# A change to a kernel

A Trainium2 kernel in Tile for eight cores. Each change is traced through the code before it is run; then its result is given, and at the end why.

## The inputs

From the reference program:

~~~python
D_MODEL = 1024
BATCH = 1
SEQ = 512
DEPTH = 2
GRID_W = 64
CTX_LEN = 256
N_MIXERS = 2
BLOCK = 128
WINDOW = 128
HEAD_DIM = 64
A_HEADS = D_MODEL // HEAD_DIM
A_KV_HEADS = max(1, A_HEADS // 8)
B_HEADS = D_MODEL // (2 * HEAD_DIM)
D_FF = 4 * D_MODEL
N_MOD = 6
ROPE_BASE = 10000.0
LN_EPS = 1e-5
SUBLN_EPS = 1e-5
NEG_INF = -1e30
DEEPNORM_ALPHA = (2 * DEPTH) ** 0.25
DEEPNORM_BETA = (8 * DEPTH) ** -0.25
N_A_LAYERS = (DEPTH + 1) // 2
N_B_LAYERS = DEPTH // 2
kernel_name = 'hybrid_swa_sink_diffattn_dit_block'
_drawn_inputs = setup_float32
def setup_float32(seed: int = 0) -> dict:
    key = jax.random.key(0)
    ks = jax.random.split(key, 32)
    D = D_MODEL
    f32 = jnp.float32
    def nrm(k, shape, fan_in, gain=1.0):
        return jax.random.normal(k, shape, f32) * (gain * fan_in ** -0.5)
    def small(k, shape, s):
        return jax.random.normal(k, shape, f32) * s
    return {
        'x': jax.random.normal(ks[0], (BATCH, SEQ, D), f32),
        'c': jax.random.normal(ks[1], (BATCH, D), f32),
        'ctx': jax.random.normal(ks[2], (BATCH, CTX_LEN, D), f32),
        'c_ctx': jax.random.normal(ks[3], (D,), f32),
        'w_ada': nrm(ks[4], (DEPTH, D, N_MOD * D), D, 0.5),
        'b_ada': small(ks[5], (DEPTH, N_MOD * D), 0.02),
        'ln1_g': 1.0 + small(ks[6], (DEPTH, D), 0.05),
        'ln1_b': small(ks[7], (DEPTH, D), 0.02),
        'ln2_g': 1.0 + small(ks[8], (DEPTH, D), 0.05),
        'ln2_b': small(ks[9], (DEPTH, D), 0.02),
        'a_wq': nrm(ks[10], (N_A_LAYERS, D, A_HEADS * HEAD_DIM), D),
        'a_wk': nrm(ks[11], (N_A_LAYERS, D, A_KV_HEADS * HEAD_DIM), D),
        'a_wv': nrm(ks[12], (N_A_LAYERS, D, A_KV_HEADS * HEAD_DIM), D),
        'a_wo': nrm(ks[13], (N_A_LAYERS, A_HEADS * HEAD_DIM, D), A_HEADS * HEAD_DIM, DEEPNORM_BETA),
        'a_sink': small(ks[14], (N_A_LAYERS, A_HEADS), 1.0),
        'b_wq': nrm(ks[15], (N_B_LAYERS, D, B_HEADS * 2 * HEAD_DIM), D),
        'b_wk': nrm(ks[16], (N_B_LAYERS, D, B_HEADS * 2 * HEAD_DIM), D),
        'b_wv': nrm(ks[17], (N_B_LAYERS, D, B_HEADS * 2 * HEAD_DIM), D),
        'b_wo': nrm(ks[18], (N_B_LAYERS, B_HEADS * 2 * HEAD_DIM, D), B_HEADS * 2 * HEAD_DIM, DEEPNORM_BETA),
        'b_lq1': small(ks[19], (N_B_LAYERS, HEAD_DIM), 0.1),
        'b_lk1': small(ks[20], (N_B_LAYERS, HEAD_DIM), 0.1),
        'b_lq2': small(ks[21], (N_B_LAYERS, HEAD_DIM), 0.1),
        'b_lk2': small(ks[22], (N_B_LAYERS, HEAD_DIM), 0.1),
        'b_subln_g': 1.0 + small(ks[23], (N_B_LAYERS, 2 * HEAD_DIM), 0.05),
        'mlp_w1': nrm(ks[24], (DEPTH, D, D_FF), D),
        'mlp_w2': nrm(ks[25], (DEPTH, D_FF, D), D_FF, DEEPNORM_BETA),
    }
def setup_float32(seed=0):
    import zlib
    import numpy as np
    out = dict(_drawn_inputs(seed))
    spreads = {}
    factors = {'ctx': 2.971,
     'b_ada': 3.228,
     'a_wq': 5.559,
     'a_wk': 5.555,
     'a_sink': 8.0,
     'b_lq1': 8.0,
     'b_lk1': 8.0,
     'b_lq2': 8.0,
     'b_lk2': 8.0,
     'b_subln_g': 8.0}
    for name, (base, spread) in spreads.items():
        noise = np.random.default_rng([zlib.crc32(name.encode()), seed]).standard_normal(out[name].shape)
        drawn = base * np.exp(spread * noise) if base else spread * noise
        out[name] = __import__('jax').numpy.asarray(drawn.astype(out[name].dtype))
    for name, factor in factors.items():
        out[name] = (out[name] * factor).astype(out[name].dtype)
    return out
def setup_inputs():
    return {k: jnp.asarray(v).astype(jnp.bfloat16) for k, v in setup_float32(0).items()}
~~~

## The kernel

This version passes the check below. Parts that the changes do not touch are left out, as marked.

~~~python
import math
import ml_dtypes
import numpy as np
import concourse.bass as bass
from concourse import mybir
from concourse.libnrt import (
    PhysicalAddress,
    get_dma_mask_from_physical,
    logical_to_physical_core_id,
)
BF = mybir.dt.bfloat16
F32 = mybir.dt.float32
ALU = mybir.AluOpType
ACT = mybir.ActivationFunctionType
AX = mybir.AxisListType
# ... lines 16 to 21 left out
KT = 8
TX = 64
TC = 32
T = TX + TC
# ... lines 26 to 33 left out
def _core_table():
# ... lines 35 to 41 left out
    for r in range(8):
        ws = 128 * (r // 4)
        win = slice(ws, ws + 384)
        own = slice(64 * r, 64 * r + 64)
# ... lines 46 to 75 left out
def kernel(tc, ins, outs):
    nc = tc.nc
    ins = {k: v[tuple(slice(None) for _ in v.shape)] for k, v in ins.items()}
    out = outs[0]
    core_tab = nc.inline_tensor(_core_table(), name="core_tab")
    shared_tab = nc.inline_tensor(_shared_table(), name="shared_tab")
    sink_tab = nc.inline_tensor(_sink_table(), name="sink_tab")
    with (
# ... lines 84 to 86 left out
        tc.psum_pool(name="pm", bufs=4) as pm,
        tc.psum_pool(name="pS", bufs=2) as pS,
    ):
        phase0 = tc.sbuf_pool(name="p0", bufs=1)
        p0 = phase0.__enter__()
        pid = nc.sync.partition_id()
        def mm_bank():
            return pm.tile([128, 512], F32, name="mm")
        def mm_bank_bf():
            return pm.tile([128, 1024], BF, name="mmb", tag="mm")
        c2 = p0.tile([128, 2], BF, name="c2")
# ... lines 98 to 134 stand in the diff
                ins_.ins,
                dep.ins.name,
                mybir.DependencyInfo(mybir.DependencyClass.Sync, mybir.DependencyReason.DATA),
                reason="load order",
            )
        def stream(dst, src, gate=None):
            d = nc.sync.dma_start(out=dst, in_=src)
            if len(issued) >= 4:
                after(d, issued[-4])
            if gate is not None:
                after(d, gate)
            issued.append(d)
        def load_w(src, gate=None):
            w = wp.tile([128, KT, 1024], BF, name="w", tag="w")
            v = src.rearrange("(k p) n -> p k n", p=128)
# ... lines 150 to 213 stand in the diff
            return vT[:, 16 * i + 8 * l : 16 * i + 8 * l + 8]
        xT = p0.tile([128, KT, 640], BF, name="xT")
        oT = p0.tile([128, KT, T], BF, name="oTown")
        def transpose_rows(src, dst, n, eng):
            ps = mm_bank_bf()
            v = ps[:, 0 : 8 * n].rearrange("p (k t) -> p k t", k=8)
            for k in range(8):
                nc.tensor.transpose(v[:, k, :], src[:, k * 128 : k * 128 + 128], ident[0:n, 0:n])
            if eng == 0:
                nc.vector.tensor_copy(dst, v)
            else:
                nc.scalar.copy(dst, v)
        for t in range(2):
            transpose_rows(xr_c[:, t, :], xT[:, :, t * 128 : t * 128 + 128], 128, t % 2)
# ... lines 228 to 240 stand in the diff
        for t in range(2):
            nc.vector.tensor_tensor(out=lp[:, t], in0=lqk[:, 2 * t], in1=lqk[:, 2 * t + 1], op=ALU.mult)
        nc.vector.tensor_reduce(out=ls[:], in_=lp[:], axis=AX.X, op=ALU.add)
        nc.scalar.activation(out=ls[:], in_=ls[:], func=ACT.Exp)
        nc.vector.tensor_tensor(out=nlam[:], in0=ls[:, 1:2], in1=ls[:, 0:1], op=ALU.subtract)
        nc.vector.tensor_scalar(out=nlam[:], in0=nlam[:], scalar1=-LAM_INIT, scalar2=None, op0=ALU.add)
        A0 = p0.tile([128, 8, 2], F32, name="A0")
        nc.vector.tensor_scalar(out=A0[:], in0=mod(0, 1), scalar1=1.0, scalar2=None, op0=ALU.add)
        sh0 = mod(0, 0)
        hT = xT
        hO = p0.tile([128, KT, T], BF, name="hO")
        def modulate(dst, src, k, j, eng=None):
            (eng or nc.vector).tensor_scalar(
                out=dst, in0=src, scalar1=A0[:, k, j : j + 1], scalar2=sh0[:, k, j : j + 1], op0=ALU.mult, op1=ALU.add
            )
# ... lines 256 to 263 stand in the diff
        kT = p0.tile([128, 640], BF, name="kT")
        ps_c, ps_w = mm_bank(), mm_bank()
        for k in range(KT):
            nc.tensor.matmul(ps_c[:, 0:256], wkv[:, 0, k, :], hT[:, k, 0:256], start=k == 0, stop=k == KT - 1)
            nc.tensor.matmul(ps_w[:, 0:384], wkv[:, 0, k, :], hT[:, k, 256:640], start=k == 0, stop=k == KT - 1)
        kraw = p0.tile([128, 384], BF, name="kraw")
        nc.vector.tensor_copy(kT[:, 0:256], ps_c[:, 0:256])
        nc.vector.tensor_copy(kraw[:], ps_w[:, 0:384])
        ps = mm_bank()
        nc.tensor.matmul(ps[:, 0:384], perm, kraw[:], start=True, stop=True)
        krs = p0.tile([128, 384], BF, name="krs")
        nc.vector.tensor_tensor(out=krs[:], in0=ps[:, 0:384], in1=sinw, op=ALU.mult)
        nc.vector.tensor_tensor(out=kraw[:], in0=kraw[:], in1=cosw, op=ALU.mult)
        nc.vector.tensor_tensor(out=kT[:, 256:640], in0=kraw[:], in1=krs[:], op=ALU.add)
        kX = p0.tile([128, 640], BF, name="kX")
        for lo, hi in ((0, 256), (256, 640)):
# ... lines 280 to 299 stand in the diff
            nc.tensor.matmul(v, perm, raw, start=True, stop=True)
            rs = wk.tile([128, 8, ncol], BF, name="rs")
            rc = wk.tile([128, 8, ncol], BF, name="rc")
            cb = coso.unsqueeze(1).to_broadcast([128, 8, ncol])
            sbb = sino.unsqueeze(1).to_broadcast([128, 8, ncol])
            nc.vector.tensor_tensor(out=rs[:], in0=v, in1=sbb, op=ALU.mult)
            nc.vector.tensor_tensor(out=rc[:], in0=raw, in1=cb, op=ALU.mult)
            nc.vector.tensor_tensor(out=dst, in0=rs[:], in1=rc[:], op=ALU.add)
        qraw = p0.tile([128, 8, TX], BF, name="qraw")
        qx = p0.tile([128, 8, TX], BF, name="qx")
        qc = p0.tile([128, 8, TC], BF, name="qc")
        for b in range(2):
            ps = mm_bank()
            v = ps[:, 0:384].rearrange("p (i t) -> p i t", i=4)
            for i in range(4):
                ii = 4 * b + i
# ... lines 316 to 386 stand in the diff
            nc.gpsimd.tensor_copy(t[:, :, 2:3], v2[:, :, 1:2])
            return t
        def bc(v3, n3):
            return v3[:, :, 0:n3].unsqueeze(3).to_broadcast([128, 8, n3, 32])
        def ln_affine(name, gl, bl, sc, sh, tn):
            A = sb.tile([128, 8, 2], F32, name=name + "A")
            B = sb.tile([128, 8, 2], F32, name=name + "B")
            nc.gpsimd.tensor_scalar(out=A[:], in0=sc, scalar1=1.0, scalar2=None, op0=ALU.add)
            nc.gpsimd.tensor_tensor(out=B[:], in0=A[:], in1=bl.unsqueeze(2).to_broadcast([128, 8, 2]), op=ALU.mult)
            nc.gpsimd.tensor_tensor(out=B[:], in0=B[:], in1=sh, op=ALU.add)
            nc.gpsimd.tensor_tensor(out=A[:], in0=A[:], in1=gl.unsqueeze(2).to_broadcast([128, 8, 2]), op=ALU.mult)
# ... lines 398 to 405 left out
        def res_affine(name, gl, bl):
            A = sb.tile([128, 8, 1], F32, name=name + "A")
            B = sb.tile([128, 8, 1], F32, name=name + "B")
            nc.gpsimd.tensor_scalar(out=A[:, :, 0], in0=gl, scalar1=ALPHA, scalar2=None, op0=ALU.mult)
            nc.gpsimd.tensor_scalar(out=B[:, :, 0], in0=bl, scalar1=ALPHA, scalar2=None, op0=ALU.mult)
            return A, B
        def add_residual(banks, gate3, xa, y, t):
            tmp = wk.tile([128, 8, t], F32, name="artmp")
            for b in range(2):
# ... lines 415 to 421 stand in the diff
                in0=banks[b][:, 0 : 4 * t].rearrange("p (m a u) -> p m a u", m=4, u=32),
                in1=bc(gate3, t // 32)[:, 4 * b : 4 * b + 4],
                op=ALU.mult,
            )
        def layer_norm_n(y, t):
            ps = mm_bank()
            for a in range(2):
                for k in range(KT):
                    nc.tensor.matmul(
                        ps[0:t, 2 * a : 2 + a], y[:, k, a, :], avg[:, 0 : 2 - a], start=k == 0, stop=k == KT - 1
                    )
            s = wk.tile([128, 4], F32, name="lns")
            rstd = wk.tile([128, 1], F32, name="lnr")
            nc.vector.tensor_copy(s[0:t, 0:2], ps[0:t, 0:2])
            nc.vector.tensor_scalar(out=s[0:t, 2:3], in0=ps[0:t, 2:3], scalar1=EPS, scalar2=None, op0=ALU.add)
# ... lines 437 to 443 stand in the diff
            )
            nc.vector.tensor_scalar(
                out=dg[0:t, 1],
                in0=ident[0:t, 0:t],
                scalar1=rstd[0:t, :],
                scalar2=s[0:t, 1:2],
                op0=ALU.mult,
                op1=ALU.mult,
            )
            pb = mm_bank()
# ... lines 454 to 474 left out
        def send(cc, dst, src, slot, sem):
            inc = 0
            for arm in tc.SwitchCoreId([POOL], n=128):
# ... lines 478 to 481 left out
                cc.remote_dma(dst, src, remote_sem=sem, pid=pa.pnc, routing_id=pa.rid, dma_engine_mask=mask_)
            return inc
        def proj(w_of, rhs, t):
            banks = [mm_bank(), mm_bank()]
            for b in range(2):
                for m in range(4):
                    mm = 4 * b + m
                    for k in range(KT):
                        nc.tensor.matmul(
                            banks[b][:, m * t : (m + 1) * t],
                            w_of[:, k, mm * 128 : mm * 128 + 128],
                            rhs[:, k, :],
                            start=k == 0,
# ... lines 495 to 501 stand in the diff
            own = None
            with tc.collective(replica_groups=GROUPS, shared_outs=[h2[:], rcv[:]], sems=7) as cc:
                pinc = cc.remote_sem_update_broadcast(cc.sems[6]).ins.remote_sem_inc()
                incs = [send(cc, h2[:, s], h2[:, 0], s, cc.sems[s - 1]) for s in (1, 2, 3)]
                for s in range(4):
                    if s:
                        cc.wait_inc(cc.sems[s - 1], incs[s - 1], acquire=[h2[:, s]])
                    for f4 in range(2):
                        ps = mm_bank()
# ... lines 511 to 517 stand in the diff
                                    start=k == 0,
                                    stop=k == KT - 1,
                                )
                        r = wk.tile([128, 4 * t], BF, name="relu", bufs=2)
                        nc.scalar.activation(out=r[:], in_=ps[:, 0 : 4 * t], func=ACT.Relu)
                        nc.vector.tensor_tensor(
                            out=u[:, s, f4 * 4 : f4 * 4 + 4, :].rearrange("p f t -> p (f t)"),
                            in0=r[:],
# ... lines 526 to 531 stand in the diff
                    if s:
                        for b in range(2):
                            gated(snd[:, s - 1, 4 * b : 4 * b + 4], banks, gate3, b, t)
                        rincs.append(send(cc, rcv[:, s - 1], snd[:, s - 1], s, cc.sems[2 + s]))
                    else:
                        own = banks
                for s in (1, 2, 3):
                    cc.wait_inc(cc.sems[2 + s], rincs[s - 1], acquire=[rcv[:, s - 1]])
                cc.wait_inc(cc.sems[6], pinc, acquire=[rcv[:]])
            for s in range(3):
                nc.vector.tensor_tensor(out=acc, in0=acc, in1=rcv[:, s], op=ALU.add)
            return own
# ... lines 544 to 548 left out
        g2 = tri(mod(0, 5), "g2_0")
        banks = proj(wo0, attT, T)
        y = sb.tile([128, 8, 2, T], BF, name="y0", tag="y", bufs=2)
        add_residual(banks, g1, xa[:], y, T)
        phase0.__exit__(None, None, None)
        phase1 = tc.sbuf_pool(name="p1", bufs=1, reuse_waits="tile")
        p1 = phase1.__enter__()
        n = layer_norm_n(y, T)
        h2 = p1.tile([128, 4, 8, T], BF, name="h2_0", tag="h2")
# ... lines 558 to 566 stand in the diff
        h1 = p1.tile([128, 8, T], BF, name="h1")
        affine(h1[:], n, A2, B2, T)
        xa2 = p1.tile([128, 8, TX], BF, name="xa2")
        nx = p1.tile([128, 8, TX], BF, name="nx")
        nc.gpsimd.tensor_copy(nx[:], n[:, :, 0:TX])
        affine1(xa2[:], nx, R2[0], R2[1], TX, nc.gpsimd)
        def alltoall(dst, src):
            with tc.collective(replica_groups=GROUPS, shared_outs=[dst], sems=1) as cc:
                inc = cc.remote_dma_broadcast_einops(dst, src, remote_sem=cc.sems[0], rearrange="R p S f -> S p R f")
                cc.wait_inc(cc.sems[0], inc, acquire=[dst])
# ... lines 577 to 579 left out
        banks = proj(wk1, h1, T)
# ... lines 581 to 588 left out
        for b in range(2):
            ps = mm_bank()
            for k in range(KT):
                nc.tensor.matmul(
                    ps[0:96, :], h1[:, k, :], wv1[:, k, 512 * b : 512 * b + 512], start=k == 0, stop=k == KT - 1
                )
            nc.scalar.copy(v1s[:, 4 * b : 4 * b + 4, :].rearrange("p s e -> p (s e)"), ps[0:96, :])
        alltoall(v1[:], v1s[:])
        q1raw = p1.tile([128, 8, TX], BF, name="q1raw")
        q1s = p1.tile([128, 8, TX], BF, name="q1s")
# ... lines 599 to 606 stand in the diff
        a1s = p1.tile([128, 8, TX], BF, name="a1s")
        a1 = p1.tile([128, 8, TX], BF, name="a1")
        q1f = q1[:].rearrange("p r t -> p (r t)")
# ... lines 610 to 631 stand in the diff
                    out=P[:].rearrange("p (a b) -> p a b", a=2),
# ... lines 633 to 649 stand in the diff
                ptv = pt[0:96, :].rearrange("p (r q) -> p r q", r=4)
                for r in range(4):
                    rr = 4 * hf + r
                    for t in range(2):
                        nc.tensor.matmul(
                            ptv[:, r, :], Ps[t][:, rr * 96 : rr * 96 + 96], dg[:, t], start=t == 0, stop=t == 1
                        )
                (nc.vector.tensor_copy if hf else nc.scalar.copy)(AT[:, 4 * hf : 4 * hf + 4, :], ptv)
# ... lines 658 to 671 stand in the diff
                out=a1s[:, 2 * b : 2 * b + 2, :].rearrange("p r t -> p (r t)"),
                in0=pt[:, 0:128],
                scalar1=sg[:],
# ... lines 675 to 680 stand in the diff
        R1 = res_affine("l1s", lnv(0, 1), lnv(1, 1))
        g2 = tri(mod(1, 5), "g2_1")
        banks = proj(wo1, a1, TX)
        y = sb.tile([128, 8, 2, TX], BF, name="y3", tag="y", bufs=2)
        add_residual(banks, g1, xa2[:], y, TX)
        n = layer_norm_n(y, TX)
        h2 = p1.tile([128, 4, 8, TX], BF, name="h2_1", tag="h2")
        affine(h2[:, 0], n, A1, B1, TX)
        xa3 = p1.tile([128, 8, TX], BF, name="xa3")
        affine1(xa3[:], n, R1[0], R1[1], TX, nc.gpsimd)
        own = mlp(1, h2, w1b, w2b, g2, xa3[:], TX)
# ... lines 692 to 700 left out
        pt = mm_bank_bf()
# ... lines 702 to 706 left out
        with tc.collective(replica_groups=GROUPS, shared_outs=[full[:]], sems=1) as cc:
            inc = cc.remote_dma_broadcast_einops(full[:], fr[:], remote_sem=cc.sems[0], repeat="R p f -> S p R f")
# ... lines 709 to 711 left out
~~~

## The check

Each version is built for the chip and then run in the instruction-level simulator with its race detector on. The run must end, and the outputs must be finite and agree with the reference within bounds. A version can fail by a data race, a semaphore race, a deadlock, NaN or inf, wrong values, a read of memory that it has not written, or a refusal by the build. The simulator fills memory that was never written with NaN and refuses most reads of bytes that still belong to an earlier tile. Tile gives a tile its slot at its first write; tiles of one tag take their slots in the order in which the code first writes them, while other ready work may be reordered; a deadlock over slots is found when the kernel is built.

## Change 1, to the kernel above

~~~diff
--- before.py
+++ after.py
@@ -98,37 +98,45 @@
         nc.scalar.dma_start(out=c2[:, 0:1], in_=ins["c"].rearrange("o p -> p o"), allow_slow_non_contiguous=True)
         nc.scalar.dma_start(out=c2[:, 1:2], in_=ins["c_ctx"].unsqueeze(1), allow_slow_non_contiguous=True)
         ada = [wp.tile([128, 6144], BF, name="ada0", tag="w")]
-        mhalf = sb.tile([128, T], F32, name="mhalf")
+        nc.sync.dma_start(out=ada[0][:, 0:2048], in_=ins["w_ada"][0, :, 0:2048])
+        vr = p0.tile([128, 2, 128], BF, name="vr")
+        tab = sb.tile([128, 640], BF, name="tab")
+        ident, avg, perm, swap, ones = (tab[:, 128 * i : 128 * i + 128] for i in range(5))
+        nc.scalar.dma_start(out=tab[:], in_=shared_tab[:, :])
+        nc.scalar.dma_start(out=vr[0:96, 0, :], in_=ins["b_ada"].rearrange("l (r p) -> (l r) p", p=128))
+        mhalf = sb.tile([128, 1], F32, name="mhalf")
         nc.vector.memset(mhalf[:], -0.5)
-        nc.sync.dma_start(out=ada[0][:, 0:2048], in_=ins["w_ada"][0, :, 0:2048])
-        tab = sb.tile([128, 640], BF, name="tab")
-        nc.scalar.dma_start(out=tab[:], in_=shared_tab[:, :])
-        ident, avg, perm, swap, ones = (tab[:, 128 * i : 128 * i + 128] for i in range(5))
+        cf = p0.tile([128, 2], F32, name="cf")
+        ce = p0.tile([128, 2], F32, name="ce")
+        scb = sb.tile([128, 2], BF, name="scb")
+        nc.vector.tensor_scalar(out=ce[:], in0=c2[:], scalar1=-80.0, scalar2=None, op0=ALU.max)
+        nc.scalar.activation(out=ce[:], in_=ce[:], func=ACT.Exp, scale=-1.0)
+        nc.vector.tensor_scalar(out=ce[:], in0=ce[:], scalar1=1.0, scalar2=None, op0=ALU.add)
+        nc.vector.reciprocal(out=cf[:], in_=ce[:])
+        nc.vector.tensor_tensor(out=scb[:], in0=cf[:], in1=c2[:], op=ALU.mult)
         xr = wp.tile([128, 6, 1024], BF, name="xr", tag="w")
         xr_c, xr_w, xr_o = xr[:, 0:2], xr[:, 2:5], xr[:, 5]
         nc.sync.dma_start(out=xr_c, in_=ins["ctx"][0].rearrange("(t p) d -> p t d", p=128))
         nc.sync.dma_start(
             out=xr_w, in_=ins["x"][0, bass.ds((pid // 4) * 128, 384), :].rearrange("(t p) d -> p t d", p=128)
         )
+        wkv = p0.tile([128, 2, KT, 128], BF, name="wkv")
+        nc.sync.dma_start(out=wkv[:, 0], in_=ins["a_wk"][0].rearrange("(k p) n -> p k n", p=128))
         nc.sync.dma_start(out=xr_o[0:64, :], in_=ins["x"][0, bass.ds(pid * 64, 64), :])
         nc.sync.dma_start(out=xr_o[64:96, :], in_=ins["ctx"][0, bass.ds(pid * 32, 32), :])
         ctab = sb.tile([128, 1280], BF, name="ctab")
         nc.sync.dma_start(out=ctab[:], in_=core_tab[bass.ds(pid * 128, 128), :])
-        vr = p0.tile([128, 2, 128], BF, name="vr")
-        nc.scalar.dma_start(out=vr[0:96, 0, :], in_=ins["b_ada"].rearrange("l (r p) -> (l r) p", p=128))
+        nc.sync.dma_start(out=wkv[:, 1], in_=ins["a_wv"][0].rearrange("(k p) n -> p k n", p=128))
         for i, n in enumerate(("ln1_g", "ln1_b", "ln2_g", "ln2_b")):
-            nc.scalar.dma_start(out=vr[16 * i : 16 * i + 16, 1, :], in_=ins[n].rearrange("l (r p) -> (l r) p", p=128))
-        nc.scalar.dma_start(out=vr[64:65, 1, :], in_=ins["b_subln_g"])
+            nc.gpsimd.dma_start(out=vr[16 * i : 16 * i + 16, 1, :], in_=ins[n].rearrange("l (r p) -> (l r) p", p=128))
+        nc.gpsimd.dma_start(out=vr[64:65, 1, :], in_=ins["b_subln_g"])
         stab = p0.tile([16, 268], BF, name="stab")
-        nc.scalar.dma_start(out=stab[:], in_=sink_tab[:, :])
+        nc.gpsimd.dma_start(out=stab[:], in_=sink_tab[:, :])
         sinkc = p0.tile([16, 1], BF, name="sinkc")
-        nc.scalar.dma_start(out=sinkc[:], in_=ins["a_sink"].rearrange("o h -> h o"), allow_slow_non_contiguous=True)
+        nc.gpsimd.dma_start(out=sinkc[:], in_=ins["a_sink"].rearrange("o h -> h o"), allow_slow_non_contiguous=True)
         lqk = p0.tile([128, 4, 64], BF, name="lqk")
         for i, n in enumerate(("b_lq1", "b_lk1", "b_lq2", "b_lk2")):
-            nc.scalar.dma_start(out=lqk[:, i, :], in_=ins[n][0].partition_broadcast(128))
-        wkv = p0.tile([128, 2, KT, 128], BF, name="wkv")
-        nc.sync.dma_start(out=wkv[:, 0], in_=ins["a_wk"][0].rearrange("(k p) n -> p k n", p=128))
-        nc.sync.dma_start(out=wkv[:, 1], in_=ins["a_wv"][0].rearrange("(k p) n -> p k n", p=128))
+            nc.gpsimd.dma_start(out=lqk[:, i, :], in_=ins[n][0].partition_broadcast(128))
         issued = []
         def after(ins_, dep):
             tc.add_manual_dep(
@@ -150,64 +158,59 @@
             for k in range(0, KT, 2):
                 stream(w[:, k : k + 2, :], v[:, k : k + 2, :], gate)
             return w
-        cf = p0.tile([128, 2], F32, name="cf")
-        ce = p0.tile([128, 2], F32, name="ce")
-        scb = sb.tile([128, 2], BF, name="scb")
-        nc.vector.tensor_scalar(out=ce[:], in0=c2[:], scalar1=-80.0, scalar2=None, op0=ALU.max)
-        nc.scalar.activation(out=ce[:], in_=ce[:], func=ACT.Exp, scale=-1.0)
-        nc.vector.tensor_scalar(out=ce[:], in0=ce[:], scalar1=1.0, scalar2=None, op0=ALU.add)
-        nc.vector.reciprocal(out=cf[:], in_=ce[:])
-        nc.vector.tensor_tensor(out=scb[:], in0=cf[:], in1=c2[:], op=ALU.mult)
         mods = sb.tile([128, 2, 48, 2], F32, name="mods")
         bT = sb.tile([128, 96], F32, name="bT")
         vT = sb.tile([128, 65], F32, name="vT")
-        def mod_chunks(l, lo, hi):
-            n = (hi - lo) * 2
+        def mod_chunks(parts):
+            n = 2 * sum(hi - lo for _, lo, hi in parts)
             ps = mm_bank()
-            for ch in range(lo, hi):
-                o = (ch - lo) * 2
-                nc.tensor.matmul(ps[:, o : o + 2], ada[l][:, ch * 128 : ch * 128 + 128], scb[:], start=True, stop=True)
-            mine = sb.tile([128, n], F32, name=f"mm{l}_{lo}")
-            ev = sb.tile([128, 8, n], F32, name=f"me{l}_{lo}")
+            o = 0
+            for l, lo, hi in parts:
+                for ch in range(lo, hi):
+                    nc.tensor.matmul(
+                        ps[:, o : o + 2], ada[l][:, ch * 128 : ch * 128 + 128], scb[:], start=True, stop=True
+                    )
+                    o += 2
+            mine = p0.tile([128, n], F32, name=f"mm{n}")
+            ev = p0.tile([128, 8, n], F32, name=f"me{n}")
             nc.vector.tensor_copy(mine[:], ps[:, 0:n])
             with tc.collective(replica_groups=GROUPS, shared_outs=[ev[:]], sems=1) as cc:
                 inc = cc.remote_dma_broadcast_einops(ev[:], mine[:], remote_sem=cc.sems[0], repeat="R p f -> S p R f")
                 cc.wait_inc(cc.sems[0], inc, acquire=[ev[:]])
                 trig = cc.last_trigger
-            dst = mods[:, l, lo:hi, :]
-            nc.vector.tensor_reduce(
-                out=dst.rearrange("p c j -> p (c j)"), in_=ev[:].rearrange("p r c -> p c r"), axis=AX.X, op=ALU.add
-            )
-            nc.vector.tensor_tensor(
-                out=dst,
-                in0=dst,
-                in1=bT[:, 48 * l + lo : 48 * l + hi].unsqueeze(2).to_broadcast([128, hi - lo, 2]),
-                op=ALU.add,
-            )
+            o = 0
+            for l, lo, hi in parts:
+                m = hi - lo
+                dst = mods[:, l, lo:hi, :]
+                nc.vector.tensor_reduce(
+                    out=dst.rearrange("p c j -> p (c j)"),
+                    in_=ev[:, :, o : o + 2 * m].rearrange("p r c -> p c r"),
+                    axis=AX.X,
+                    op=ALU.add,
+                )
+                nc.vector.tensor_tensor(
+                    out=dst,
+                    in0=dst,
+                    in1=bT[:, 48 * l + lo : 48 * l + hi].unsqueeze(2).to_broadcast([128, m, 2]),
+                    op=ALU.add,
+                )
+                o += 2 * m
             return trig
         def transpose_vecs():
             ps = mm_bank_bf()
             nc.tensor.transpose(ps[:, 0:96], vr[0:96, 0, :], ident[0:96, 0:96])
-            nc.tensor.transpose(ps[:, 128:193], vr[0:65, 1, :], ident[0:65, 0:65])
             nc.vector.tensor_copy(bT[:], ps[:, 0:96])
-            nc.vector.tensor_copy(vT[:], ps[:, 128:193])
         transpose_vecs()
-        gate0 = mod_chunks(0, 0, 16)
+        gate0 = mod_chunks([(0, 0, 16)])
         wq0 = load_w(ins["a_wq"][0], gate0)
-        wo0 = load_w(ins["a_wo"][0])
         for i in range(1, 3):
             stream(ada[0][:, 2048 * i : 2048 * i + 2048], ins["w_ada"][0, :, 2048 * i : 2048 * i + 2048])
-        w1 = load_w(ins["mlp_w1"][0])
         ada.append(wp.tile([128, 6144], BF, name="ada1", tag="w"))
         for i in range(3):
             stream(ada[1][:, 2048 * i : 2048 * i + 2048], ins["w_ada"][1, :, 2048 * i : 2048 * i + 2048])
+        wo0 = load_w(ins["a_wo"][0])
+        w1 = load_w(ins["mlp_w1"][0])
         w2 = load_w(ins["mlp_w2"][0])
-        wk1 = load_w(ins["b_wk"][0])
-        wv1 = load_w(ins["b_wv"][0])
-        wq1 = load_w(ins["b_wq"][0])
-        wo1 = load_w(ins["b_wo"][0])
-        w1b = load_w(ins["mlp_w1"][1])
-        w2b = load_w(ins["mlp_w2"][1])
         def mod(l, m):
             return mods[:, l, m * 8 : m * 8 + 8, :]
         def lnv(i, l):
@@ -228,13 +231,11 @@
         for t in range(3):
             transpose_rows(xr_w[:, t, :], xT[:, :, 256 + t * 128 : 384 + t * 128], 128, t % 2)
         transpose_rows(xr_o[0:96, :], oT[:], 96, 1)
-        sk = sb.tile([128, 12], F32, name="sk")
+        ps = mm_bank_bf()
+        nc.tensor.transpose(ps[:, 0:65], vr[0:65, 1, :], ident[0:65, 0:65])
+        nc.vector.tensor_copy(vT[:], ps[:, 0:65])
         sr = p0.tile([16, 12], BF, name="sr")
         nc.vector.tensor_tensor(out=sr[:], in0=stab[:, 256:268], in1=sinkc[:].to_broadcast([16, 12]), op=ALU.mult)
-        ps = mm_bank()
-        nc.tensor.matmul(ps[:, 0:8], stab[:, 0:128], sr[:, 0:8], start=True, stop=True)
-        nc.tensor.matmul(ps[:, 8:12], stab[:, 128:256], sr[:, 8:12], start=True, stop=True)
-        nc.vector.tensor_copy(sk[:], ps[:, 0:12])
         lp = p0.tile([128, 2, 64], F32, name="lp")
         ls = p0.tile([128, 2], F32, name="ls")
         nlam = sb.tile([128, 1], F32, name="nlam")
@@ -256,8 +257,14 @@
         for k in range(KT):
             modulate(hT[:, k, 0:256], xT[:, k, 0:256], k, 1)
             modulate(hT[:, k, 256:640], xT[:, k, 256:640], k, 0)
-            modulate(hO[:, k, 0:TX], oT[:, k, 0:TX], k, 0)
-            modulate(hO[:, k, TX:T], oT[:, k, TX:T], k, 1)
+        for j, sl in enumerate((slice(0, TX), slice(TX, T))):
+            shape = [128, KT, sl.stop - sl.start]
+            nc.gpsimd.tensor_tensor(
+                out=hO[:, :, sl], in0=oT[:, :, sl], in1=A0[:, :, j : j + 1].to_broadcast(shape), op=ALU.mult
+            )
+            nc.gpsimd.tensor_tensor(
+                out=hO[:, :, sl], in0=hO[:, :, sl], in1=sh0[:, :, j : j + 1].to_broadcast(shape), op=ALU.add
+            )
         cosw, coso = ctab[:, 0:384], ctab[:, 384:448]
         sinw, sino = ctab[:, 448:832], ctab[:, 832:896]
         mask = ctab[:, 896:1280]
@@ -280,20 +287,6 @@
             ps = mm_bank()
             nc.tensor.matmul(ps[:, 0 : hi - lo], swap, kT[:, lo:hi], start=True, stop=True)
             nc.scalar.copy(kX[:, lo:hi], ps[:, 0 : hi - lo])
-        vS = p0.tile([128, 5, 128], BF, name="vS")
-        for grp in ((0, 1, 2, 3), (4,)):
-            ps = mm_bank()
-            for i, t in enumerate(grp):
-                for k in range(KT):
-                    nc.tensor.matmul(
-                        ps[:, i * 128 : i * 128 + 128],
-                        hT[:, k, t * 128 : t * 128 + 128],
-                        wkv[:, 1, k, :],
-                        start=k == 0,
-                        stop=k == KT - 1,
-                    )
-            n = len(grp)
-            nc.scalar.copy(vS[:, grp[0] : grp[0] + n, :], ps[:, 0 : n * 128].rearrange("p (t n) -> p t n", t=n))
         def rope_own(raw, dst, ncol):
             ps = mm_bank()
             v = ps[:, 0 : 8 * ncol].rearrange("p (i t) -> p i t", i=8)
@@ -316,71 +309,108 @@
                 for k in range(KT):
                     lhs = wq0[:, k, ii * 128 : ii * 128 + 128]
                     nc.tensor.matmul(v[:, i, :], lhs, hO[:, k, :], start=k == 0, stop=k == KT - 1)
-            nc.vector.tensor_copy(qraw[:, 4 * b : 4 * b + 4, :], v[:, :, 0:TX])
-            nc.scalar.copy(qc[:, 4 * b : 4 * b + 4, :], v[:, :, TX:T])
+            nc.vector.tensor_scalar(
+                out=qraw[:, 4 * b : 4 * b + 4, :], in0=v[:, :, 0:TX], scalar1=0.125, scalar2=None, op0=ALU.mult
+            )
+            nc.scalar.mul(qc[:, 4 * b : 4 * b + 4, :], v[:, :, TX:T], 0.125)
         rope_own(qraw[:], qx[:], TX)
+        vS = p0.tile([128, 5, 128], BF, name="vS")
+        for grp in ((0, 1, 2, 3), (4,)):
+            ps = mm_bank()
+            for i, t in enumerate(grp):
+                for k in range(KT):
+                    nc.tensor.matmul(
+                        ps[:, i * 128 : i * 128 + 128],
+                        hT[:, k, t * 128 : t * 128 + 128],
+                        wkv[:, 1, k, :],
+                        start=k == 0,
+                        stop=k == KT - 1,
+                    )
+            n = len(grp)
+            nc.scalar.copy(vS[:, grp[0] : grp[0] + n, :], ps[:, 0 : n * 128].rearrange("p (t n) -> p t n", t=n))
+        mod_chunks([(0, 16, 48), (1, 0, 48)])
+        wk1 = load_w(ins["b_wk"][0])
         attT = p0.tile([128, 8, T], BF, name="attT")
-        def smax_unit(S_parts, sink_col, P, n):
+        zcol = p0.tile([16, 1], BF, name="zcol")
+        nc.gpsimd.memset(zcol[:], -1e30)
+        def keys(hh, g):
+            return (kT if hh == g else kX)[64 * hh : 64 * hh + 64]
+        def att_scores(un):
+            kind, i, hh = un
+            lo = 64 * hh
+            S = pS.tile([128, 2, 512], F32, name="S")
+            if kind:
+                lhs = qx[lo : lo + 64, 2 * i : 2 * i + 2, :].rearrange("p i t -> p (i t)")
+                kk, n, a, w = keys(hh, i // 2), 640, 2, 321
+                nc.tensor.matmul(S[:, 0, 0:320], lhs, kk[:, 0:320], start=True, stop=False)
+                nc.tensor.matmul(S[:, 1, 0:320], lhs, kk[:, 320:640], start=True, stop=False)
+                nc.tensor.matmul(S[:, 0, 256:320], ident, mask[:, 0:64], start=False, stop=True)
+                nc.tensor.matmul(S[:, 1, 0:320], ident, mask[:, 64:384], start=False, stop=True)
+                sel, col = stab[:, 0:128], 4 * hh + i
+                nc.tensor.matmul(S[:, 0, 320:321], sel, sr[:, col : col + 1], start=True, stop=True)
+                nc.tensor.matmul(S[:, 1, 320:321], sel, zcol[:], start=True, stop=True)
+            else:
+                lhs = qc[lo : lo + 64, 4 * i : 4 * i + 4, :].rearrange("p i t -> p (i t)")
+                n, a, w = 256, 1, 257
+                nc.tensor.matmul(S[:, 0, 0:256], lhs, keys(hh, i)[:, 0:256], start=True, stop=True)
+                sel, col = stab[:, 128:256], 8 + 2 * hh + i
+                nc.tensor.matmul(S[:, 0, 256:257], sel, sr[:, col : col + 1], start=True, stop=True)
+            P = wk.tile([128, 2, 322], BF, name="P", bufs=4)
             m = wk.tile([128, 4], F32, name="sm", bufs=6)
-            nc.vector.tensor_reduce(out=m[:, 0:1], in_=S_parts, axis=AX.XY, op=ALU.max)
-            nc.vector.tensor_scalar(
-                out=m[:, 1:2], in0=m[:, 0:1], scalar1=0.125, scalar2=sink_col, op0=ALU.mult, op1=ALU.max
-            )
-            nc.vector.tensor_scalar(out=m[:, 1:2], in0=m[:, 1:2], scalar1=-1.0, scalar2=None, op0=ALU.mult)
+            nc.vector.tensor_reduce(out=m[:, 0:1], in_=S[:, 0:a, 0:w], axis=AX.XY, op=ALU.max, negate=True)
             nc.scalar.activation(
-                out=P.rearrange("p (a b) -> p a b", a=S_parts.shape[1]),
-                in_=S_parts,
-                func=ACT.Exp,
-                bias=m[:, 1:2],
-                scale=0.125,
-                accum_out=m[:, 2:3],
-            )
-            nc.scalar.activation(out=m[:, 3:4], in_=sink_col, func=ACT.Exp, bias=m[:, 1:2])
-            nc.vector.tensor_tensor(out=m[:, 2:3], in0=m[:, 2:3], in1=m[:, 3:4], op=ALU.add)
-            nc.vector.reciprocal(out=m[:, 2:3], in_=m[:, 2:3])
-            nc.vector.tensor_scalar(out=P, in0=P, scalar1=m[:, 2:3], scalar2=None, op0=ALU.mult)
-        def pv_unit(P, n, hh, g, dst, a):
-            nt = n // 128
+                out=P[:, 0:a, 0:w], in_=S[:, 0:a, 0:w], func=ACT.Exp, bias=m[:, 0:1], accum_out=m[:, 2:3]
+            )
+            nc.vector.reciprocal(out=m[:, 3:4], in_=m[:, 2:3])
+            return P, m
+        def att_values(un, P, m, oS):
+            kind, i, hh = un
+            g = i // 2 if kind else i
+            nt = 5 if kind else 2
             pt = mm_bank_bf()
-            for j in range(nt):
-                nc.tensor.transpose(pt[:, j * 128 : j * 128 + 128], P[:, j * 128 : j * 128 + 128], ident)
+            if kind:
+                blocks = [P[:, 0, 0:128], P[:, 0, 128:256], None, P[:, 1, 64:192], P[:, 1, 192:320]]
+            else:
+                blocks = [P[:, 0, 0:128], P[:, 0, 128:256]]
+            for j, src in enumerate(blocks):
+                sl = slice(j * 128, j * 128 + 128)
+                if src is None:
+                    nc.tensor.transpose(pt[0:64, sl], P[:, 0, 256:320], ident)
+                    nc.tensor.transpose(pt[64:128, sl], P[:, 1, 0:64], ident)
+                else:
+                    nc.tensor.transpose(pt[:, sl], src, ident)
             PT = wk.tile([128, 640], BF, name="PT", bufs=2)
-            nc.scalar.copy(PT[:, 0:n], pt[:, 0:n])
+            cutc = 256 if kind else 128
+            nc.vector.tensor_copy(PT[:, 0:cutc], pt[:, 0:cutc])
+            nc.scalar.copy(PT[:, cutc : nt * 128], pt[:, cutc : nt * 128])
             po = mm_bank()
-            lo = 64 * hh
             for j in range(nt):
                 nc.tensor.matmul(
-                    po[lo : lo + 64, 0:128],
+                    po[:, 0:64],
+                    PT[:, j * 128 : j * 128 + 128],
                     vS[:, j, 64 * g : 64 * g + 64],
-                    PT[:, j * 128 : j * 128 + 128],
                     start=j == 0,
                     stop=j == nt - 1,
                 )
-            nc.vector.tensor_copy(dst, po[lo : lo + 64, 0:128].rearrange("p (a t) -> p a t", a=a))
-        def keys(hh, g):
-            return (kT if hh == g else kX)[64 * hh : 64 * hh + 64]
-        for hh in range(2):
-            lo = 64 * hh
-            for g in range(2):
-                S = pS.tile([128, 2, 512], F32, name="S")
-                lhs = qc[lo : lo + 64, 4 * g : 4 * g + 4, :].rearrange("p i t -> p (i t)")
-                nc.tensor.matmul(S[:, 0, 0:256], lhs, keys(hh, g)[:, 0:256], start=True, stop=True)
-                P = wk.tile([128, 640], BF, name="P", bufs=4)
-                smax_unit(S[:, 0:1, 0:256], sk[:, 8 + 2 * hh + g : 9 + 2 * hh + g], P[:, 0:256], 256)
-                pv_unit(P[:, 0:256], 256, hh, g, attT[lo : lo + 64, 4 * g : 4 * g + 4, TX:T], 4)
-            for j in range(4):
-                g = j // 2
-                S = pS.tile([128, 2, 512], F32, name="S")
-                lhs = qx[lo : lo + 64, 2 * j : 2 * j + 2, :].rearrange("p i t -> p (i t)")
-                nc.tensor.matmul(S[:, 0, 0:320], lhs, keys(hh, g)[:, 0:320], start=True, stop=False)
-                nc.tensor.matmul(S[:, 1, 0:320], lhs, keys(hh, g)[:, 320:640], start=True, stop=False)
-                nc.tensor.matmul(S[:, 0, 256:320], ident, mask[:, 0:64], start=False, stop=True)
-                nc.tensor.matmul(S[:, 1, 0:320], ident, mask[:, 64:384], start=False, stop=True)
-                P = wk.tile([128, 640], BF, name="P", bufs=4)
-                smax_unit(S[:, :, 0:320], sk[:, 4 * hh + j : 4 * hh + j + 1], P[:], 640)
-                pv_unit(P[:], 640, hh, g, attT[lo : lo + 64, 2 * j : 2 * j + 2, 0:TX], 2)
-        mod_chunks(0, 16, 48)
-        mod_chunks(1, 0, 48)
+            nc.vector.tensor_scalar(
+                out=oS[:, 64 * hh : 64 * hh + 64], in0=po[:, 0:64], scalar1=m[:, 3:4], scalar2=None, op0=ALU.mult
+            )
+            if hh:
+                pt = mm_bank_bf()
+                nc.tensor.transpose(pt[:, 0:128], oS[:], ident)
+                a = 2 if kind else 4
+                dst = attT[:, 2 * i : 2 * i + 2, 0:TX] if kind else attT[:, 4 * i : 4 * i + 4, TX:T]
+                nc.scalar.copy(dst, pt[:, 0:128].rearrange("p (a t) -> p a t", a=a))
+        units = [(k, i, hh) for k, i in ((1, 0), (1, 1), (1, 2), (1, 3), (0, 0), (0, 1)) for hh in range(2)]
+        pend = {}
+        oS = None
+        for n in range(len(units) + 2):
+            if n >= 2:
+                if units[n - 2][2] == 0:
+                    oS = wk.tile([128, 128], BF, name="oS", bufs=2)
+                att_values(units[n - 2], *pend.pop(n - 2), oS)
+            if n < len(units):
+                pend[n] = att_scores(units[n])
         def tri(v2, name):
             t = sb.tile([128, 8, 3], F32, name=name)
             nc.gpsimd.tensor_copy(t[:, :, 0:2], v2[:, :, 0:1].to_broadcast([128, 8, 2]))
@@ -415,7 +445,8 @@
                 sl = slice(4 * b, 4 * b + 4)
                 gated(tmp[:, sl, :], banks, gate3, b, t)
                 nc.vector.tensor_tensor(out=y[:, sl, 0, :], in0=tmp[:, sl, :], in1=xa[:, sl, :], op=ALU.add)
-                nc.scalar.activation(out=y[:, sl, 1, :], in_=y[:, sl, 0, :], func=ACT.Square)
+                last = nc.scalar.activation(out=y[:, sl, 1, :], in_=y[:, sl, 0, :], func=ACT.Square)
+            return last
         def gated(dst, banks, gate3, b, t):
             nc.vector.tensor_tensor(
                 out=dst.rearrange("p m (a u) -> p m a u", u=32),
@@ -437,7 +468,7 @@
             nc.vector.scalar_tensor_tensor(
                 out=s[0:t, 3:4], in0=s[0:t, 0:1], scalar=s[0:t, 1:2], in1=s[0:t, 2:3], op0=ALU.mult, op1=ALU.add
             )
-            nc.gpsimd.tensor_tensor(out=rstd[0:t, :], in0=s[0:t, 3:4], in1=mhalf[0:t, 0:1], op=ALU.pow)
+            nc.gpsimd.tensor_tensor(out=rstd[0:t, :], in0=s[0:t, 3:4], in1=mhalf[0:t, :], op=ALU.pow)
             dg = wk.tile([128, 2, t], BF, name="lnd")
             nc.vector.tensor_scalar(
                 out=dg[0:t, 0], in0=ident[0:t, 0:t], scalar1=rstd[0:t, :], scalar2=None, op0=ALU.mult
@@ -495,7 +526,7 @@
                             stop=k == KT - 1,
                         )
             return banks
-        def mlp(l, h2, w1s, w2s, gate3, acc, t):
+        def mlp(l, h2, w1s, w2s, gate3, acc, t, hook=None):
             u = p1.tile([128, 4, 8, t], BF, name=f"u{l}", tag="u")
             snd = p1.tile([128, 3, 8, t], BF, name=f"snd{l}", tag="snd")
             rcv = p1.tile([128, 3, 8, t], BF, name=f"rcv{l}", tag="rcv")
@@ -511,7 +542,7 @@
                         for f in range(4):
                             ff = f4 * 4 + f
                             for k in range(KT):
-                                nc.tensor.matmul(
+                                last = nc.tensor.matmul(
                                     ps[:, f * t : (f + 1) * t],
                                     w1s[:, k, ff * 128 : ff * 128 + 128],
                                     h2[:, s, k, :],
@@ -526,6 +557,8 @@
                             in1=r[:],
                             op=ALU.mult,
                         )
+                    if s == 1 and hook is not None:
+                        hook(last)
                 rincs = []
                 for s in (1, 2, 3, 0):
                     banks = proj(w2s, u[:, s], t)
@@ -558,9 +591,15 @@
         affine(h2[:, 0], n, A1, B1, T)
         xa1 = p1.tile([128, 8, T], BF, name="xa1")
         affine1(xa1[:], n, R1[0], R1[1], T, nc.gpsimd)
-        own = mlp(0, h2, w1, w2, g2, xa1[:], T)
+        late = {}
+        def load_kvq(gate):
+            late["wv1"] = load_w(ins["b_wv"][0], gate)
+            late["wq1"] = load_w(ins["b_wq"][0])
+        own = mlp(0, h2, w1, w2, g2, xa1[:], T, load_kvq)
+        wv1, wq1 = late["wv1"], late["wq1"]
         y2 = sb.tile([128, 8, 2, T], BF, name="y2", tag="y", bufs=2)
-        add_residual(own, g2, xa1[:], y2, T)
+        gate = add_residual(own, g2, xa1[:], y2, T)
+        wo1 = load_w(ins["b_wo"][0], gate)
         n = layer_norm_n(y2, T)
         A2, B2 = ln_affine("l1i", lnv(2, 0), lnv(3, 0), mod(1, 1), mod(1, 0), T)
         R2 = res_affine("l1r", lnv(2, 0), lnv(3, 0))
@@ -599,8 +638,12 @@
         q1 = p1.tile([128, 8, TX], BF, name="q1")
         banks = proj(wq1, h1[:, :, 0:TX], TX)
         for b in range(2):
-            nc.vector.tensor_copy(
-                q1raw[:, 4 * b : 4 * b + 4, :].rearrange("p i t -> p (i t)"), banks[b][:, 0 : 4 * TX]
+            nc.vector.tensor_scalar(
+                out=q1raw[:, 4 * b : 4 * b + 4, :].rearrange("p i t -> p (i t)"),
+                in0=banks[b][:, 0 : 4 * TX],
+                scalar1=0.125,
+                scalar2=None,
+                op0=ALU.mult,
             )
         rope_own(q1raw[:], q1s[:], TX)
         alltoall(q1[:], q1s[:])
@@ -610,22 +653,21 @@
         k1f = k1[:].rearrange("p r t -> p (r t)")
         sg = p1.tile([128, 1], F32, name="sg")
         nc.gpsimd.tensor_scalar(out=sg[:], in0=vT[:, 64:65], scalar1=1.0 - LAM_INIT, scalar2=None, op0=ALU.mult)
-        for b in range(4):
-            Ps, sm = [], wk.tile([128, 8], F32, name="sm1", bufs=3)
+        def diff_scores(b):
+            Ps, sm = [], wk.tile([128, 8], F32, name="sm1", bufs=4)
             for t in range(2):
                 lo = 64 * t
                 S = pS.tile([128, 2, 512], F32, name="S")
                 for hh in range(2):
-                    nc.tensor.matmul(
+                    first = nc.tensor.matmul(
                         S[:, hh, 0:384],
                         q1f[lo : lo + 64, b * 128 : b * 128 + 128],
                         k1f[lo : lo + 64, hh * 384 : hh * 384 + 384],
                         start=True,
                         stop=True,
                     )
-                nc.vector.tensor_reduce(out=sm[:, t : t + 1], in_=S[:, :, 0:384], axis=AX.XY, op=ALU.max)
-                nc.vector.tensor_scalar(
-                    out=sm[:, t : t + 1], in0=sm[:, t : t + 1], scalar1=-0.125, scalar2=None, op0=ALU.mult
+                nc.vector.tensor_reduce(
+                    out=sm[:, t : t + 1], in_=S[:, :, 0:384], axis=AX.XY, op=ALU.max, negate=True
                 )
                 P = wk.tile([128, 768], BF, name="P1", tag="P", bufs=4)
                 nc.scalar.activation(
@@ -633,17 +675,19 @@
                     in_=S[:, :, 0:384],
                     func=ACT.Exp,
                     bias=sm[:, t : t + 1],
-                    scale=0.125,
                     accum_out=sm[:, 2 + t : 3 + t],
                 )
                 Ps.append(P)
+            if b == 0:
+                late["first"] = first
+            return Ps, sm
+        def diff_values(b, Ps, sm):
             nc.vector.reciprocal(out=sm[:, 4:6], in_=sm[:, 2:4])
-            nc.vector.tensor_tensor(out=sm[:, 5:6], in0=sm[:, 5:6], in1=nlam[:], op=ALU.mult)
             dg = wk.tile([128, 2, 128], BF, name="dg", bufs=2)
-            for t in range(2):
-                nc.vector.tensor_scalar(
-                    out=dg[:, t], in0=ident, scalar1=sm[:, 4 + t : 5 + t], scalar2=None, op0=ALU.mult
-                )
+            nc.vector.tensor_scalar(out=dg[:, 0], in0=ident, scalar1=sm[:, 4:5], scalar2=None, op0=ALU.mult)
+            nc.vector.tensor_scalar(
+                out=dg[:, 1], in0=ident, scalar1=sm[:, 5:6], scalar2=nlam[:], op0=ALU.mult, op1=ALU.mult
+            )
             AT = wk.tile([96, 8, 128], BF, name="AT", tag="PT", bufs=2)
             for hf in range(2):
                 pt = mm_bank()
@@ -658,14 +702,18 @@
             po = mm_bank()
             for r in range(8):
                 nc.tensor.matmul(po[:, 0:128], AT[:, r, :], v1[:, r, :], start=r == 0, stop=r == 7)
-            o2 = wk.tile([128, 128], BF, name="o2")
+            o2 = wk.tile([128, 128], BF, name="o2", bufs=2)
+            o1 = wk.tile([128, 128], F32, name="o1", bufs=2)
             nc.scalar.activation(out=o2[:], in_=po[:, 0:128], func=ACT.Square, accum_out=sm[:, 6:7])
+            nc.scalar.copy(o1[:], po[:, 0:128])
+            return o1, sm
+        def diff_norm(b, o1, sm):
             nc.vector.tensor_scalar(
                 out=sm[:, 6:7], in0=sm[:, 6:7], scalar1=1.0 / 128, scalar2=EPS, op0=ALU.mult, op1=ALU.add
             )
-            nc.gpsimd.tensor_tensor(out=sm[:, 6:7], in0=sm[:, 6:7], in1=mhalf[:, 0:1], op=ALU.pow)
-            on = wk.tile([128, 128], BF, name="on")
-            nc.vector.tensor_scalar(out=on[:], in0=po[:, 0:128], scalar1=sm[:, 6:7], scalar2=None, op0=ALU.mult)
+            nc.gpsimd.tensor_tensor(out=sm[:, 7:8], in0=sm[:, 6:7], in1=mhalf[:], op=ALU.pow)
+            on = wk.tile([128, 128], BF, name="on", bufs=2)
+            nc.vector.tensor_scalar(out=on[:], in0=o1[:], scalar1=sm[:, 7:8], scalar2=None, op0=ALU.mult)
             pt = mm_bank_bf()
             nc.tensor.transpose(pt[:, 0:128], on[:], ident)
             nc.vector.tensor_scalar(
@@ -675,6 +723,16 @@
                 scalar2=None,
                 op0=ALU.mult,
             )
+        sc_, va_ = {}, {}
+        for b in range(6):
+            if b < 4:
+                sc_[b] = diff_scores(b)
+            if 1 <= b < 5:
+                va_[b - 1] = diff_values(b - 1, *sc_[b - 1])
+            if b >= 2:
+                diff_norm(b - 2, *va_[b - 2])
+        w1b = load_w(ins["mlp_w1"][1], late["first"])
+        w2b = load_w(ins["mlp_w2"][1])
         alltoall(a1[:], a1s[:])
         g1 = tri(mod(1, 2), "g1_1")
         A1, B1 = ln_affine("l1m", lnv(0, 1), lnv(1, 1), mod(1, 4), mod(1, 3), TX)
~~~

### Trace

1. The hunks, in order.
- Start-up: `mhalf` shrinks to `[128, 1]`; the `ce`/`cf`/`scb` chain moves up; `vr` row 1, `stab`, `sinkc` and `lqk` load from the gpsimd queue; `wkv` loads move earlier.
- `mod_chunks` takes parts; `mine`/`ev` move to `p0`; tag `w` order changes; `wk1` and later weights load later.
- `vT` gets its own transpose; `sk` goes.
- `hO` is computed on gpsimd in two whole-tile operations per slice.
- `vS` moves down; 0.125 goes into q; attention is rewritten with a sink column, `zcol`, `oS` and a two-deep pipeline.
- `add_residual` returns its last activation; `layer_norm_n` reads `mhalf[0:t, :]`; `mlp` gains `hook`.
- `wv1`, `wq1`, `wo1`, `w1b`, `w2b` are gated.
- Layer 1 attention splits into three functions, with `o1`.

2. Start-up operands. `c2` is loaded by two scalar DMAs before `ce` reads it. `tab` and `vr[0:96, 0]` are loaded before `transpose_vecs`, which now reads only those. `vr[0:65, 1]` comes from five gpsimd DMAs, covering rows 0 to 63 and 64, and is read by the later transpose into `ps[:, 0:65]`. The odd count of 65 two-byte elements zeroes one half-word after it, in a bank that nobody reads there. `vT` is first read through `lnv` and `sg`, both later. None of these DMAs casts or transposes.

3. `mod_chunks`. The first call has n = 2·16 = 32. The second has n = 2·(32+48) = 160, so `ps[:, 0:160]` is 640 bytes and stays in one 2 KiB bank. `o` runs 0, 2, ..., 158. On readback, part one takes `ev` columns 0 to 64 and part two 64 to 160, with biases 16:48 and 48:96. The names `mm32` and `mm160` differ. Bytes: formerly `sb` held 36·(32+64+96) = 6912; now `p0` holds 36·(32+160) = 6912. `wk` grows about 2 KiB, and the total cannot be formed.

4. Is `mine` reused in phase 1 while a send still reads it? It now lives in `p0`, which closes after `add_residual`. The send is an instruction that names `mine[:]` as source, and `p1` then opens with `reuse_waits="tile"`, so the tile release covers that accessor. `ev` is acquired by `wait_inc` and read by reductions before the exit.

5. Tag `w`. The order of first writes is ada0, xr, wq0, ada1, wo0, w1, w2, wk1, wv1, wq1, wo1, w1b, w2b, full. The bufs value is left out. Could a load wait on something behind itself? ada1 needs at most xr's release. `mod_chunks` needs ada0 and ada1 only, and both come before wo0. The gate of wv1 is a layer 0 `mlp` matmul at s = 1, which reads w1 and h2; w2 is written earlier. wo1's gate needs the residual of `own`, which needs w1 and w2. w1b's gate is `late["first"]`, a matmul on q1 and k1, needing wk1 and wq1. Each gate depends only on earlier tiles in the order, and `issued[-4]` always points backwards, so no cycle forms.

6. `hO`. The first operation writes oT·A0 in bf16, the second adds `sh0` in place. Slice 0:64 uses j = 0 and 64:96 uses j = 1, as the removed calls did. All operands are SBUF, legal for gpsimd; the extra bf16 rounding is small.

7. Attention, first unit (1, 0, 0). S banks 0 and 1 take 320 columns each. Then the mask adds to columns 256:320 of bank 0 and 0:320 of bank 1. Then column 320 gets a `start=True` matmul. Does that clear kill a live sum? It clears bits, not data, and it follows the mask matmuls on a queue where matmuls start and complete in program order. Could the scheduler lift it between score and mask? The mask matmul and the column 320 matmul write the same bank of one tile, S, and Tile gives such a TensorE pair queue order, in the order of the code.

8. The value of column 320 in bank 1 is the sum of selector entries times -1e30. The selector table is left out; it picked heads by partition for the old `sk`, so each partition has some entry set. Sixteen rows at most give -1.6e31, finite, and Exp gives 0. Bank 0 gives the sink itself. q already carries 0.125 and the sink does not, matching the old `scale=0.125` with an unscaled sink. The max is taken over sink and scores, and `accum_out` includes exp(sink - max), so `m[:, 3:4]` is the same denominator.

9. Values. Keys 0:128 and 128:256 come from P row 0. Key block 2 joins `P[:, 0, 256:320]` on partitions 0:64 and `P[:, 1, 0:64]` (keys 320:384) on 64:128. Blocks 3 and 4 are `P[:, 1, 64:192]` and 192:320, that is 384:512 and 512:640. `po` is [query, 64]; the scaling is per query; `oS` collects hh = 0 and 1; its transpose gives (hh, d) rows, which is `attT`'s layout with a = 2 or 4. Vector and scalar both read `pt`, two engines on one bank, but Tile serializes such a pair within a tensor.

10. Pipeline slots. At n = 0 and 1 only scores run; at n = 2 values of unit 0 precede scores of unit 2; n = 12 and 13 only drain. At most two P tiles (bufs 4) and two `m` (bufs 6) carry over. The S tile is free after Exp. `oS` is made when hh = 0 and used by the next unit.

11. Row tiles. For unit (0, i, 1), the score matmul reads partitions 64:128 and writes `S[:, 0, 0:256]`; the next matmul reads partitions 0:16 and writes `S[:, 0, 256:257]`, the same bank. The Trainium skill's PSUM page says that writes from different row tiles of one tiling mode into one bank and quadrant collide, and Tile gives TensorE pairs only queue order. Here one matmul has K = 64 and the other K = 16, so the tile heights are 64 and 32, two modes; the measured statement covers one mode. For kind 1 the full-height mask matmuls stand between. This stays open as a possible conflict.

12. Layer 1. At b = 1, `diff_scores(1)` takes two P tiles beside two of b = 0, total 4 of 4; `diff_values(0)` frees two before b = 2. `sm1` peaks at three of 4; `o1` at two of 2. `sm` columns 0 to 7 are distinct. `nlam` enters as `scalar2`, giving the same product. `o1` takes over from `po`, both reads on scalar. `a1s` is complete after b = 5, before `alltoall`. `mhalf[0:t, :]` and `mhalf[:]` are one column wide, as the pow operands are.

13. Weighing. No ordering, slot or value fault was found. The riskiest new access is the sink matmul of unit (0, i, 1) beside the row-64 score matmul in one bank. What speaks for it is the order on the queue together with the different tile heights (K = 64 against K = 16). A pass is forecast, with a bank conflict as the main alternative.

Verdict before the run: it passes the check (chance of passing: 62 in 100).

### Result

The version passed the check.

## Why change 1 passed

A near version read memory that it had not written, or went out of bounds:

~~~text
concourse.bass_interp.WorkerFailure: Worker process crashed during simulation: 1 (exit code 1), 2 (exit code 1), 3 (exit code 1), 4 (exit code 1), 5 (exit code 1), 6 (exit code 1), 7 (exit code 1)
Worker 1 raised RuntimeError: Attempt to read data for sbuf tensor bT_158 (id: 21) accessed memory that's uninitialized
(The other workers' errors are in this exception's `raised`, and on stderr.)
~~~

From that version to this one:

~~~diff
--- before.py
+++ after.py
@@ -201,6 +201,6 @@
             nc.tensor.transpose(ps[:, 0:96], vr[0:96, 0, :], ident[0:96, 0:96])
             nc.vector.tensor_copy(bT[:], ps[:, 0:96])
+        transpose_vecs()
         gate0 = mod_chunks([(0, 0, 16)])
-        transpose_vecs()
         wq0 = load_w(ins["a_wq"][0], gate0)
         for i in range(1, 3):
@@ -370,5 +370,4 @@
             pt = mm_bank_bf()
             if kind:
-                blocks = [(0, 0, 128), (0, 128, 256), (0, 256, 320), (1, 0, 128), (1, 128, 256), (1, 256, 320)]
                 blocks = [P[:, 0, 0:128], P[:, 0, 128:256], None, P[:, 1, 64:192], P[:, 1, 192:320]]
             else:
~~~

The case turns on this rule, taken from the message and the code: the part of a tile that a vector instruction reads must be written, in code order, before that read. Tile draws a dependency only from accesses already made, so a later write cannot feed an earlier read.

`mod_chunks` ends each part by adding `in1=bT[:, 48 * l + lo : 48 * l + hi]`. For `[(0, 0, 16)]` that is `bT[:, 0:16]`. The only writer of `bT` is `nc.vector.tensor_copy(bT[:], ps[:, 0:96])` inside `transpose_vecs`. This version calls `transpose_vecs()` just before `gate0 = mod_chunks([(0, 0, 16)])`, and its inputs are already loaded: `vr[0:96, 0, :]` and `tab` by the scalar queue's DMAs.

The near version made that call after `mod_chunks`. Its first bias add then had no earlier writer, and the run stopped with `sbuf tensor bT_158` and "uninitialized". The message names the tensor, not the instruction; the first bias add is the likely reader. The near version's other difference is a `blocks` list that is overwritten at once, so it is inert.

The second call reads `bT[:, 16:48]` and `bT[:, 48:96]`, which the same copy covers.

The trace in hindsight. The forecast was right, but no step decided it: step 2 checked what `transpose_vecs` reads, step 3 the bias columns, and neither closed that `bT` is written before the first bias add.

Step 1 is loose in listing `wq1` and `w2b` as gated: the code passes a gate only for `wv1`, `wo1` and `w1b`, and the other two follow through `after(d, issued[-4])`. Step 8 is false in "`m[:, 3:4]` is the same denominator": `nc.vector.reciprocal(out=m[:, 3:4], in_=m[:, 2:3])` makes it the reciprocal of it. Step 8 also rests on the left-out selector table, and step 5's "at most xr's release" on the left-out buffer count of tag `w`; the pass shows that the build found no slot deadlock.

Step 11's doubt, a row-64 score matmul beside the sink matmul in one bank, gave no report in the simulator. On a chip it was not run and stays open.

To carry over. When a change moves or splits helper functions that fill tiles through closures, list each tile a helper reads and confirm that the call which writes it stands earlier in the code than the first call which reads it.
